# A change to a kernel

A Trainium2 kernel in raw Bass. Each change is traced through the code before it is run; then its result is given, and at the end why.

## The inputs

From the reference program:

~~~python
D_MODEL = 2048
BATCH = 1
SEQ = 512
DEPTH = 1
Q_BLOCK = 128
HEAD_WIDTH = 128
MLA_HEADS = (D_MODEL // 2) // HEAD_WIDTH
MLA_NOPE_DIM = 128
MLA_ROPE_DIM = 64
MLA_V_DIM = 128
MLA_QK_DIM = MLA_NOPE_DIM + MLA_ROPE_DIM
MLA_Q_RANK = 768
MLA_KV_RANK = 512
MLA_WIDTH = MLA_HEADS * MLA_V_DIM
FOX_HEADS = (D_MODEL // 2) // HEAD_WIDTH
FOX_HEAD_DIM = HEAD_WIDTH
FOX_WIDTH = FOX_HEADS * FOX_HEAD_DIM
D_MIX = MLA_WIDTH + FOX_WIDTH
ROPE_THETA = 10000.0
NORM_EPS = 1e-6
IN_SPLITS = (MLA_Q_RANK, MLA_KV_RANK, MLA_ROPE_DIM, MLA_WIDTH,
             FOX_WIDTH, FOX_WIDTH, FOX_WIDTH, FOX_HEADS, FOX_WIDTH)
D_IN = (MLA_Q_RANK + MLA_KV_RANK + MLA_ROPE_DIM + MLA_WIDTH
        + 4 * FOX_WIDTH + FOX_HEADS)
D_MIX_2 = D_MODEL
RMS_EPS = 1e-6
NEG_INF = -1e30
TINY = 1e-30
WIDTH_A = D_MIX_2 // 2
HEAD_DIM_A = 128
N_HEADS_A = WIDTH_A // HEAD_DIM_A
N_KV_A = 2
GROUP_A = N_HEADS_A // N_KV_A
KV_A = N_KV_A * HEAD_DIM_A
CMP_BLOCK = 32
CMP_STRIDE = 16
CMP_HIDDEN = 256
def setup_inputs(seed=0):
    out = dict(first_inputs(seed))
    for name, value in second_inputs(seed + 1).items():
        if name != "x":
            out[name + "_2"] = value
    return out
def setup_inputs(seed=0):
    import zlib
    import numpy as np
    out = dict(_drawn_inputs(seed))
    spreads = {}
    factors = {'g_q_latent': 8.0,
     'g_kv_latent': 7.053,
     'g_post': 4.019,
     'cmp_k_w1_2': 3.95,
     'cmp_k_w2_2': 3.97,
     'cmp_k_pos_2': 8.0,
     'cmp_v_pos_2': 6.965,
     'sinks_2': 27.795,
     'norm_g_2': 8.0,
     'final_g_2': 32.801}
    for name, (base, spread) in spreads.items():
        noise = np.random.default_rng([zlib.crc32(name.encode()), seed]).standard_normal(out[name].shape)
        drawn = base * np.exp(spread * noise) if base else spread * noise
        out[name] = __import__('jax').numpy.asarray(drawn.astype(out[name].dtype))
    for name, factor in factors.items():
        out[name] = (out[name] * factor).astype(out[name].dtype)
    return out
~~~

## The kernel

This version passes the check below. Parts that the changes do not touch are left out, as marked.

~~~python
import math
from contextlib import ExitStack
import concourse.bass as bass
from concourse import mybir
import numpy as np
F32 = mybir.dt.float32
F32R = mybir.dt.float32r
BF16 = mybir.dt.bfloat16
I32 = mybir.dt.int32
ALU = mybir.AluOpType
ACT = mybir.ActivationFunctionType
AX = mybir.AxisListType
S = 512
P = 128
NQ = S // P
D = 2048
KT = D // P
# ... lines 18 to 23 left out
SLOTS = 4
LEAD = 2
U_MISC = 0
# ... lines 27 to 30 left out
U_MLA = U_G6 + 4
U_OUT1 = U_MLA + 32
U_CMPIN = U_OUT1 + 32
U_KV = U_CMPIN + 8
# ... lines 35 to 47 left out
N_MLA = N_G6 + 2
N_OUT1 = N_MLA + 28
N_CMPIN = N_OUT1 + 16
# ... lines 51 to 58 left out
COL = [0, 512, 896, 1152]
CAUSAL = 1280
WROW = [0, 128, 384, 640]
WCOL = [0, 256, 512, 768]
BANDED = 896
EARLY = [10, 11, 8, 9, 0, 1, 2, 3, 4, 5, 6, 12, 13, 14, 15, 7]
# ... lines 65 to 71 stand in the diff
FIRST_BANK = {2: 0, 3: 1, 4: 2}
PRE = [32, 32, 32, 0]
SC_FOX, SC_MLA, SC_A, SC_B = 128 ** -0.5, 192 ** -0.5, 128 ** -0.5, 64 ** -0.5
class At:
    def __init__(self, base, lap=0, per=0):
        self.base, self.lap, self.per = base, lap, per
    def __call__(self, more=0):
        return self.base + more + self.lap * self.per if self.per else self.base + more
    def on(self, more):
        return At(self.base + more, self.lap, self.per)
    def slot(self):
        assert self.per % SLOTS == 0
        return self.base % SLOTS
    def round(self):
        r = self.base // SLOTS
        return r + self.lap * (self.per // SLOTS) if self.per else r
# ... lines 88 to 91 left out
def _build(nc, d, ctx):
# ... lines 93 to 95 left out
    def place(name, shape, dtype=F32, offset=None):
        size = int(np.prod(shape[1:])) * (2 if dtype == BF16 else 4)
        if offset is None:
            offset = at["next"]
            at["next"] = offset + -(-size // 32) * 32
        at[name] = offset
        assert offset + size <= base + arena, (name, offset + size - base - arena)
        return nc.alloc_sbuf_tensor_at(name, shape, dtype, offset=offset)
    raw = [place(f"raw{s}", [P, 1024]) for s in range(SLOTS)]
    wh = [place(f"wh{s}", [P, 1024], F32R) for s in range(SLOTS)]
    wl = [place(f"wl{s}", [P, 1024], F32R) for s in range(SLOTS)]
    xh = place("xh", [P, KT, S], F32R)
    xl = place("xl", [P, KT, S], F32R)
    o = place("o", [P, KT, S])
    rb = place("rb", [P, S])
    y = place("y", [P, S])
    yv = place("yv", [P, S])
    e_t = place("e_t", [P, S])
# ... lines 114 to 118 left out
    ones = place("ones", [P, P])
# ... lines 120 to 129 left out
    stage = at["next"]
    acc = place("acc", [P, S], offset=at["prob"])
    sq = [place("sq0", [P, S], offset=at["prob"] + 2048), place("sq1", [P, S], offset=at["prob"] + 4096)]
    nrm = place("nrm", [P, S], offset=at["ptl"])
    nrt = place("nrt", [P, S], offset=at["ptl"] + 2048)
    def pair(name, shape, offset=None):
# ... lines 136 to 155 left out
    ang = [e_t, y, gate]
# ... lines 157 to 161 left out
    va = pair("va", [P, NQ, P])
    qr = [place("qr_a", [P, S], F32R), place("qr_b", [P, S], F32R)]
    cosq, sinq = place("cosq", [P, S]), place("sinq", [P, S])
    rkv = place("rkv", [P, S], offset=at["prob"] + 5120)
    rq = place("rq", [P, S], offset=at["gate"])
    qb = pair("qb", [P, S], offset=at["xh"] + 12 * 2048)
# ... lines 168 to 173 stand in the diff
    vcp = place("vcp", [96, 2, P], F32R)
    gat = place("gat", [P, NQ, 24])
    kv0 = at["next"]
    def group_kv(g, where):
        def both(name, shape, first, second):
            return place(name + "_h", shape, F32R, first), place(name + "_l", shape, F32R, second)
        end = where + 4352
        last = at["ptl"] + 5120 if g else end + 10240
        ksx = both(f"ks{g}", [P, 32 + S], where, where + 2176)
        return {"ksx": ksx, "kc": [part[:, 0:32] for part in ksx], "ks": [part[:, 32:32 + S] for part in ksx],
                "kw": both(f"kw{g}", [P, S], end, end + 2048),
                "vs": both(f"vs{g}", [P, NQ, P], end + 4096, end + 6144),
                "vw": both(f"vw{g}", [P, NQ, P], end + 8192, last)}
# ... lines 187 to 202 left out
    oh = [place("oh0", [P, KT, 256], offset=kv0 + 4096), place("oh1", [P, KT, 256], offset=at["xh"])]
    xr2 = [place("xr20", [P, S], offset=kv0), place("xr21", [P, S], offset=kv0 + 2048)]
    names = [("g_pre", 16), ("g_q", QR_T), ("g_kv", KV_T), ("g_post", 16), ("g_2", 16), ("g_fin", 16),
# ... lines 206 to 210 left out
    def c(name, j=0, w=1):
        return cvec[:, cv[name][0] + j:cv[name][0] + j + w]
    def bank(name):
        return ctx.enter_context(nc.psum_tensor(name, [P, S], F32))
    sb = [bank(f"scores{i}") for i in range(4)]
    pj = [bank(f"strip{i}") for i in range(2)]
    po, px = bank("outputs"), bank("odds")
    last_bank = ((pj[N_OUT2 % 2], pj[1 - N_OUT2 % 2]), (sb[0], sb[1]))
    def sem(name):
        return ctx.enter_context(nc.semaphore(name))
    raw_full = [sem(f"raw_full{s}") for s in range(SLOTS)]
    w_hi, w_lo, w_used = sem("w_hi"), sem("w_lo"), sem("w_used")
    cvec_in, consts_in, x_in = sem("cvec_in"), sem("consts_in"), [sem(f"x_in{i}") for i in range(9)]
    pos_in, tri_in, tab2_in = sem("pos_in"), sem("tri_in"), sem("tab2_in")
    x_hi, x_lo, sq_done, sq_used = sem("x_hi"), sem("x_lo"), sem("sq_done"), sem("sq_used")
    acc_ready, sum_done, ms_done, rs_done, rb_done = (sem("acc_ready"), sem("sum_done"), sem("ms_done"),
                                                      sem("rs_done"), sem("rb_done"))
    y_done, ev_act, r_done = sem("y_done"), sem("ev_act"), sem("r_done")
    vt_done = sem("vt_done")
    s_done, nm_done, p_exp, p_norm = sem("s_done"), sem("nm_done"), sem("p_exp"), sem("p_norm")
    pn_tile = sem("pn_tile")
    pt_done, pt_hi, pt_lo, pv_done, o_done = (sem("pt_done"), sem("pt_hi"), sem("pt_lo"), sem("pv_done"),
                                              sem("o_done"))
    sc_done, pc_exp, pc_norm, ptc_done, ptc_hi, ptc_lo = (sem("sc_done"), sem("pc_exp"), sem("pc_norm"),
                                                          sem("ptc_done"), sem("ptc_hi"), sem("ptc_lo"))
    red, tab, lfs, lft, cumd, selc = sem("red"), sem("tab"), sem("lfs"), sem("lft"), sem("cumd"), sem("selc")
    krd, lat_act, cumh = sem("krd"), sem("lat_act"), sem("cumh")
    xn_in, xn_done, xn_out = sem("xn_in"), sem("xn_done"), sem("xn_out")
    xn_in2 = sem("xn_in2")
    xr1_in, x_added = sem("xr1_in"), [sem(f"x_added{i}") for i in range(4)]
    gad, hact, hdve, hpe, fin, stored = sem("gad"), sem("hact"), sem("hdve"), sem("hpe"), sem("fin"), sem("stored")
    blk_made, blk_hi, blk_lo, hid_turned = sem("blk_made"), sem("blk_hi"), sem("blk_lo"), sem("hid_turned")
    prescaled, fin_pool = sem("prescaled"), sem("fin_pool")
    kraw_in, kr_roped, kr_hi = sem("kraw_in"), sem("kr_roped"), sem("kr_hi")
    scaled, part_done = sem("scaled"), sem("part_done")
    low_out, low_in = sem("low_out"), sem("low_in")
    warm = sem("warm")
    blk_zero = sem("blk_zero")
    diag_done, spread = sem("diag_done"), sem("spread")
    four_done, raw_first, first_hi, first_lo = sem("four_done"), sem("raw_first"), sem("first_hi"), sem("first_lo")
    block = ctx.enter_context(nc.Block())
    @block.sync
    def _(sp):
        sp.dma_start(cvec[:, :n], d["cvec"]).then_inc(cvec_in, 16)
        def x_part(i):
            tiles = slice(X_PARTS[i], X_PARTS[i + 1])
            sp.dma_start(o[:, tiles, :], d["xt"][:, tiles, :]).then_inc(x_in[i], 16)
        def first_unit(u):
            sp.dma_start(raw[u % SLOTS][:, :], d["w"][u, :, :]).then_inc(raw_full[u % SLOTS], 16)
# ... lines 260 to 266 left out
        for i in range(5, 9):
            sp.wait_ge(w_lo, i - 4)
            x_part(i)
            first_unit(i - 1)
            if i == 5:
                for dst, name in ((ident, "ident"), (ones, "ones"), (identb, "identb"), (maskd, "maskd"),
                                  (maskw, "maskw"), (maskc, "maskc")):
                    sp.dma_start(dst[:, :], d[name]).then_inc(consts_in, 16)
        with sp.Fori(2, U_END // SLOTS) as r:
            for s in range(SLOTS):
                sp.wait_ge(w_lo, r * SLOTS + (s + 1 - SLOTS))
                sp.dma_start(raw[s][:, :], d["w"][bass.ds(r * SLOTS + s, 1), :, :].rearrange("a p n -> p (a n)"))\
                  .then_inc(raw_full[s], 16)
        for u in range(U_END // SLOTS * SLOTS, U_END):
            sp.wait_ge(w_lo, u + 1 - SLOTS)
            sp.dma_start(raw[u % SLOTS][:, :], d["w"][u, :, :]).then_inc(raw_full[u % SLOTS], 16)
# ... lines 283 to 291 left out
    def _(g):
        g.memset(nrt[:, :], 0.0).then_inc(warm, 1)
        g.wait_ge(x_in[1], 16)
        g.dma_start(posi[:, :], d["pos"]).then_inc(pos_in, 16)
        g.wait_ge(x_lo, KT)
        g.dma_start(sel[:, :, :], d["sel"]).then_inc(tri_in, 16)
        g.dma_start(trif[:, :], d["tri"]).then_inc(tri_in, 16)
# ... lines 299 to 317 stand in the diff
            x_is_added(j)
        xn_store(12)
        g.wait_ge(r_done, N_KVB)
        g.dma_start(cos2[:, :], d["cos_b"]).then_inc(tab2_in, 16)
        g.dma_start(sin2[:, :], d["sin_b"]).then_inc(tab2_in, 16)
# ... lines 323 to 325 left out
        with g.Fori(0, KT // 2 - 1) as i:
# ... lines 327 to 331 left out
        for hf in range(2):
            g.wait_ge(rb_done, 5 + hf)
            for j in range(POOL_TILES):
                g.tensor_tensor(oh[hf][:, j, :], o[:, j, TOKENS[hf]], rb[:, TOKENS[hf]], ALU.mult).then_inc(fin_pool, 1)
    def three(pe, out, ah, al, bh, bl, first, last, shared=False):
        pe.matmul(out, ah, bh, start=first, stop=False, skip_group_check=shared)
        pe.matmul(out, ah, bl, start=False, stop=False, skip_group_check=shared)
        return pe.matmul(out, al, bh, start=False, stop=last, skip_group_check=shared)
    def unit(pe, u, tiles, out, first, last, operand=(xh, xl), ready=None, free=None, used=True):
        s = u.slot()
        pe.wait_ge(w_lo, u(1))
        if free is not None:
            pe.wait_ge(y_done, free)
        for i, (a, b) in enumerate(tiles):
# ... lines 346 to 348 left out
            ins = three(pe, out, wh[s][:, cols], wl[s][:, cols], operand[0][:, b, :], operand[1][:, b, :],
                        first and i == 0, last and i == len(tiles) - 1)
        if used:
            ins.then_inc(w_used, 1)
    def half(pe, u, n_at, h, free, ready=None, into=None):
        unit(pe, u, [(i, 8 * h + i) for i in range(8)], (into or pj[n_at % 2])[:, :], h == 0, h == 1,
# ... lines 355 to 382 left out
    def pe_out(pe, a, vv, first=True, last=True, outs_done=None):
        if first and outs_done is not None:
            pe.wait_ge(o_done, outs_done)
        for t in range(NQ):
            pe.wait_ge(pt_lo, 4 * a + t + 1)
            cols = slice(COL[t], COL[t] + S - P * t)
            ins = three(pe, po[:, P * t:S], vv[0][:, t, :], vv[1][:, t, :], pth[:, cols], ptl[:, cols],
                        first and t == 0, last and t == NQ - 1)
        if last:
# ... lines 392 to 398 left out
    def pe_together(pe, u, n_at, steps, count, order=NATURAL, strips=(0, 1)):
        for j in steps:
            pe.wait_ge(x_lo, count + j + 1)
            for s in strips:
                at_ = At(u + 2 * (j // 8) + s)
                if j % 8 == 0:
                    pe.wait_ge(w_lo, at_(1))
                if j == 0 and n_at + s >= 2:
                    pe.wait_ge(y_done, n_at + s - 1)
                cols = slice(P * (j % 8), P * (j % 8) + P)
                ins = three(pe, pj[(n_at + s) % 2][:, :], wh[at_.slot()][:, cols], wl[at_.slot()][:, cols],
                            xh[:, order[j], :], xl[:, order[j], :], j == 0, j == KT - 1)
                if j % 8 == 7:
# ... lines 412 to 420 stand in the diff
                pe.wait_ge(first_hi, 1)
                pe.wait_ge(x_hi, 1)
                for s in range(4):
                    pe.matmul(outs[s][:, :], wh[0][:, P * s:P * s + P], xh[:, 0, :], start=True, stop=False)
                pe.wait_ge(first_lo, 1)
                for s in range(4):
                    pe.matmul(outs[s][:, :], wl[0][:, P * s:P * s + P], xh[:, 0, :], start=False, stop=False)
                pe.wait_ge(x_lo, 1)
                for s in range(4):
                    pe.matmul(outs[s][:, :], wh[0][:, P * s:P * s + P], xl[:, 0, :], start=False, stop=False)
                steps = steps[4:]
            for j, s in steps:
# ... lines 433 to 445 stand in the diff
    def pe_sum(pe, i, squares=acc):
        if i == 0:
            pe.wait_ge(sq_used, KT)
        else:
            pe.wait_ge(acc_ready, i)
        pe.matmul(px[:, :], ones[:, :], squares[:, :], start=True, stop=True).then_inc(sum_done, 1)
    def pe_token_sums(pe, i, squared):
        pe.wait_ge(acc_ready, i)
        for t in range(NQ):
            pe.matmul(px[:, t:t + 1], acc[:, P * t:P * t + P], ones[:, 0:1], start=t == 0, stop=False,
                      skip_group_check=True)
        pe.wait_ge(ev_act, squared)
        for t in range(NQ):
            ins = pe.matmul(px[:, t:t + 1], e_t[:, P * t:P * t + P], ones[:, 0:1], start=False, stop=t == NQ - 1,
                            skip_group_check=True)
        ins.then_inc(sum_done, 1)
    def pe_spread(pe, k_, banks):
        for out in banks:
            pe.wait_ge(diag_done, NQ * (k_ + 1))
            pe.matmul(out[:, :], ones[:, :], gate[:, :], start=True, stop=True).then_inc(spread, 1)
    @block.tensor
    def _(pe):
# ... lines 468 to 474 stand in the diff
            ins = pe.transpose(px[:, P * t:P * t + P], yv[:, P * t:P * t + P], ident[:, :])
        ins.then_inc(lft, 1)
        u = At(U_FOX + 7)
        pe.wait_ge(w_lo, u(1))
        for i in range(8):
# ... lines 480 to 489 left out
            ins = three(pe, pj[(N_FOX + 3) % 2][:, :], wh[u.slot()][:, cols], wl[u.slot()][:, cols], xh[:, 8 + i, :], xl[:, 8 + i, :],
                        False, i == 7)
        ins.then_inc(w_used, 1)
        def fox(h, u, n_, last):
            for s in range(8):
# ... lines 495 to 502 left out
                if not last and s == 7:
                    pe_turn_v(pe, n_(3))
                half(pe, u.on(s), n_.base + s // 2, s % 2, n_(s // 2 - 1))
        with pe.Fori(0, NHEAD - 1) as h:
# ... lines 507 to 510 left out
        with pe.Fori(0, 4) as i:
            for s in range(4):
                half(pe, At(U_LAT + s, i, 4), N_LAT + s // 2, s % 2, N_LAT - 1 + s // 2 + i * 2)
        for s in range(16, 20):
            half(pe, At(U_LAT + s), N_LAT + s // 2, s % 2, N_LAT - 1 + s // 2)
            if s == 16:
                pe_sum(pe, 1)
        half(pe, At(U_G6), N_G6, 0, N_G6 - 1)
        pe.wait_ge(ms_done, 2)
        pe_sum(pe, 2, sq[0])
# ... lines 521 to 523 left out
        def mla_unit(s, u, n_, first):
# ... lines 525 to 540 left out
            into = sb[FIRST_BANK[which]] if first and which in FIRST_BANK else pj[(which + N_G6 + 1) % 2]
            unit(pe, u.on(s), tiles, into[:, :], f, l, ready=(x_lo, KT) if first else None,
# ... lines 543 to 545 left out
        def mla(p, u, n_, steps):
# ... lines 547 to 551 left out
            else:
                pe_together(pe, U_OUT1, N_OUT1, range(8), 2 * KT - 6, EARLY, (0,))
# ... lines 554 to 556 left out
            else:
                pe_together(pe, U_OUT1, N_OUT1, range(1), 2 * KT - 6, EARLY, (1,))
# ... lines 559 to 562 left out
            else:
                pe_together(pe, U_OUT1, N_OUT1, range(1, 5), 2 * KT - 6, EARLY, (1,))
# ... lines 565 to 572 left out
            else:
                pe_together(pe, U_OUT1, N_OUT1, range(5, 8), 2 * KT - 6, EARLY, (1,))
                pe_together(pe, U_OUT1, N_OUT1, range(8, 11), 2 * KT - 6, EARLY)
# ... lines 576 to 578 left out
            else:
                pe_together(pe, U_OUT1, N_OUT1, range(11, 13), 2 * KT - 6, EARLY)
# ... lines 581 to 588 left out
        with pe.Fori(0, 3) as p:
            mla(p, At(U_MLA + 8, p, 8), At(N_MLA + 7, p, 7), True)
        mla(3, At(U_OUT1), At(N_OUT1), False)
        for steps, strips in ((range(13, 15), (0,)), (range(13, 15), (1,)), (range(15, KT), (0, 1))):
            pe_together(pe, U_OUT1, N_OUT1, steps, 2 * KT - 6, EARLY, strips)
        for s in range(4):
            half(pe, At(U_OUT1 + 4 + s), N_OUT1 + s // 2, s % 2, None, into=sb[s // 2])
        with pe.Fori(1, KT // 2 - 1) as i:
# ... lines 597 to 606 stand in the diff
            pe.wait_ge(gad, which + 1)
            for m in range(2):
                ins = pe.transpose(sb[2 + which][:, 64 * m:64 * m + 64], hid[:, P * m:P * m + P], ident[0:64, 0:64])
            ins.then_inc(hid_turned, 1)
        def w1_unit(i):
            which = i // 8
# ... lines 613 to 615 left out
            pe.wait_ge(w_lo, u(1))
            for a in range(4):
                j = 4 * (i % 8) + a
                cols = slice(256 * a, 256 * a + 256)
                pe.matmul(sb[which][:, 0:256], blkp[which][:, j, :], wh[u.slot()][:, cols], start=j == 0, stop=False)
                ins = pe.matmul(sb[which][:, 0:256], blkp[which][:, j, :], wl[u.slot()][:, cols], start=False,
                                stop=j == JB - 1)
            ins.then_inc(w_used, 1)
# ... lines 624 to 631 left out
        def gate_half(h):
            u = At(U_GA + h)
            pe.wait_ge(w_lo, u(1))
            if h == 0:
                pe.wait_ge(y_done, N_GA - 1)
            out = pj[N_GA % 2]
            for i in range(8):
                t0 = P * i
                pe.matmul(out[0:56, :], wh[u.slot()][:, t0:t0 + 56], xh[:, 8 * h + i, :], start=h == 0 and i == 0,
                          stop=False, skip_group_check=True)
                ins = pe.matmul(out[0:24, :], wh[u.slot()][:, t0:t0 + 24], xl[:, 8 * h + i, :], start=False,
                                stop=h == 1 and i == 7, skip_group_check=True)
            ins.then_inc(w_used, 1)
# ... lines 645 to 653 left out
        pe.wait_ge(w_lo, u(1))
        pe.wait_ge(r_done, N_A)
        for which in range(2):
            for m in range(2):
                cols = slice(256 * which + 128 * m, 256 * which + 128 * m + 128)
                ins = three(pe, px[:, 64 * which:64 * which + 64], wh[u.slot()][:, cols], wl[u.slot()][:, cols],
                            hidp[0][:, which, m, :], hidp[1][:, which, m, :], m == 0, m == 1)
        ins.then_inc(w_used, 1)
# ... lines 662 to 785 left out
        for steps, strips in ((range(12, 15), (0,)), (range(12, 15), (1,)), (range(15, KT), (0, 1))):
# ... lines 787 to 792 left out
        def last_strip(j, hf, steps):
            if hf == 0:
                pe.wait_ge(y_done, N_OUT2 + j - 1)
            for k_ in steps:
                u = U_END - 4 + 2 * (j - 14) + k_ // 8
                if k_ % 8 == 0:
                    pe.wait_ge(w_lo, u + 1)
# ... lines 800 to 805 left out
        def half_sums(hf):
            pe.wait_ge(acc_ready, 5 + hf)
# ... lines 808 to 810 left out
            pe.wait_ge(ev_act, N_OUT2 + KT - 4 + 2 * hf)
# ... lines 812 to 815 left out
        def half_spread(hf, banks):
            pe.wait_ge(diag_done, NQ + 2 * hf + 2)
            for out in banks:
                pe.matmul(out[:, 0:256], ones[:, :], gate[:, TOKENS[hf]], start=True, stop=True).then_inc(spread, 1)
# ... lines 820 to 830 left out
    def act_hi(a, u, cols=1024):
        s = u.slot()
        a.wait_ge(raw_full[s], (u.round() + 1) * 16)
        if u.per or u.base >= SLOTS:
            a.wait_ge(w_used, u(1 - SLOTS))
        a.activation(wh[s][:, :cols], raw[s][:, :cols], ACT.Copy).then_inc(w_hi, 1)
    def act_part(a, n_, dst, src):
        a.wait_ge(y_done, n_ + 1)
        a.activation(dst, src, ACT.Copy).then_inc(ev_act, 1)
    def act_part_v(a, turned, dst, src=px):
        a.wait_ge(vt_done, turned)
        a.activation(dst, src[:, :].rearrange("p (t d) -> p t d", t=NQ), ACT.Copy).then_inc(ev_act, 1)
    def act_gate(a, n_, src):
        a.wait_ge(y_done, n_ + 1)
        a.activation(e_t[:, :], src, ACT.Tanh, scale=0.5).then_inc(ev_act, 1)
# ... lines 846 to 861 left out
    def act_root(a, i, c0=0, c1=NQ):
        a.wait_ge(ms_done, i + 1)
        a.activation(nms[:, c0:c1], nm[:, c0:c1], ACT.Sqrt).then_inc(rs_done, 1)
    @block.scalar
    def _(a):
# ... lines 867 to 869 left out
        a.activation(wh[0][:, 0:512], raw[0][:, 0:512], ACT.Copy).then_inc(first_hi, 1)
        for j in range(KT):
            if j in X_PARTS:
                a.wait_ge(x_in[X_PARTS.index(j)], 16)
            a.activation(xh[:, j, :], o[:, j, :], ACT.Copy, scale=c("g_pre", j)).then_inc(x_hi, 1)
            if j == 0:
                a.wait_ge(raw_full[0], 16)
                a.activation(wh[0][:, 512:1024], raw[0][:, 512:1024], ACT.Copy).then_inc(w_hi, 1)
            if j >= 2:
                a.wait_ge(sq_used, j - 1)
            a.activation(sq[j % 2][:, :], o[:, j, :], ACT.Square).then_inc(sq_done, 1)
# ... lines 881 to 939 left out
        def two_strips(u, evac):
            act_hi(a, u.on(2))
            act_hi(a, u.on(3))
            evac(0)
            act_hi(a, u.on(4))
            act_hi(a, u.on(5))
            evac(1)
# ... lines 947 to 950 left out
        def lat_square(n_, src):
            a.wait_ge(y_done, n_ + 1)
            a.activation(e_t[:, :], src, ACT.Square).then_inc(ev_act, 1)
        def lat_hi(tiles):
            for j in tiles:
                g_ = c("g_q", j) if j < QR_T else c("g_kv", j - QR_T)
                a.activation(xh[:, j, :], lat[:, j, :], ACT.Copy, scale=g_).then_inc(x_hi, 1)
# ... lines 958 to 974 left out
        a.wait_ge(w_used, U_G6 + 3)
        lat_hi(range(8))
        a.wait_ge(w_used, U_G6 + 4)
        lat_hi(range(8, QR_T + KV_T))
        act_gate(a, N_G6 + 1, y[:, :])
        def mla_evacs(n_, k_):
            if k_ in (2, 6):
                return
            if k_ == 3:
                a.wait_ge(y_done, n_(3) + 1)
                a.activation(qr[0][0:64, :], y[0:64, :], ACT.Copy)
                a.activation(qr[1][64:128, :], y[64:128, :], ACT.Copy).then_inc(ev_act, 1)
# ... lines 987 to 993 left out
        u0 = At(U_MLA)
# ... lines 995 to 1006 left out
        def out_hi(tiles):
            for j in tiles:
                a.activation(xh[:, j, :], o[:, j, :], ACT.Copy).then_inc(x_hi, 1)
        def mla(p, u, n_, steps):
# ... lines 1011 to 1013 left out
            else:
                a.wait_ge(w_used, U_OUT1)
# ... lines 1016 to 1050 left out
        with a.Fori(0, 3) as p:
            mla(p, At(U_MLA + 8, p, 8), At(N_MLA + 7, p, 7), True)
        mla(3, At(U_OUT1), At(N_OUT1), False)
        out_hi(EARLY[13:15])
        for j in range(2):
            act_hi(a, At(U_OUT1 + 4 + j))
        a.wait_ge(o_done, 16)
        out_hi(EARLY[15:])
        def out_square(n_, src):
            a.wait_ge(y_done, n_ + 1)
            a.activation(e_t[:, :], src, ACT.Square).then_inc(ev_act, 1)
# ... lines 1062 to 1078 stand in the diff
            a.activation(sq[j % 2][:, :], o[:, j, :], ACT.Square).then_inc(sq_done, 1)
            if j in (5, 7, 9, 11):
                act_hi(a, At(U_CMPIN + (j + 3) // 2))
        act_hi(a, At(U_CMPIN + 8))
        act_rms(a, 4)
        act_hi(a, At(U_CMPIN + 9))
# ... lines 1085 to 1087 left out
        for g_ in range(2):
# ... lines 1089 to 1091 left out
            two_strips(At(U_KV + 4 * g_), evac)
# ... lines 1093 to 1096 left out
        def hidden_tanh(which):
            a.wait_ge(w_used, U_KVV + 12 * which + 12)
# ... lines 1099 to 1116 left out
        a.activation(gat[:, :, :], px[:, :].rearrange("p (t d) -> p t d", t=NQ)[:, :, 0:24], ACT.Tanh,
                     scale=0.5).then_inc(ev_act, 1)
# ... lines 1119 to 1122 left out
        a.wait_ge(w_used, U_W2 + 1)
# ... lines 1124 to 1130 left out
        def a_head(h, g_, u, n_, last):
# ... lines 1132 to 1163 left out
        a.activation(vbz[0][:, 1, :, 64:128], pxv[:, :, 64:128], ACT.Copy).then_inc(ev_act, 1)
# ... lines 1165 to 1206 left out
        a.wait_ge(w_used, U_OUT2 - 1)
# ... lines 1208 to 1225 left out
        for hf in range(2):
            for j in range(2):
                a.wait_ge(y_done, N_OUT2 + 15 + 2 * hf + j)
                a.activation(e_t[:, TOKENS[hf]], o[:, 14 + j, TOKENS[hf]], ACT.Square).then_inc(ev_act, 1)
            act_root(a, 5 + hf, 2 * hf, 2 * hf + 2)
            a.wait_ge(spread, 2 + 2 * hf)
            a.activation(rb[:, TOKENS[hf]], (po, sb[2])[hf][:, 0:256], ACT.Copy).then_inc(rb_done, 1)
    def lo(v_, u, cols=1024):
        s = u.slot()
        v_.wait_ge(w_hi, u(1))
        v_.tensor_tensor(wl[s][:, :cols], raw[s][:, :cols], wh[s][:, :cols].bitcast(F32), ALU.subtract)\
          .then_inc(w_lo, 1)
    def take(v_, n_, bank_, used, times, dst, done=w_used):
# ... lines 1239 to 1242 left out
    def take_rope(v_, bank_, used, cos_, sin_, half_, dst, rows=P, done=w_used):
# ... lines 1244 to 1252 left out
        v_.tensor_tensor(dst, dst, e_t[0:rows, :], ALU.add).then_inc(y_done, 1)
    def rest(v_, n_, dst, src, hi):
        v_.drain()
        v_.wait_ge(ev_act, n_ + 1)
# ... lines 1257 to 1259 left out
    def rest_v(v_, n_, pr, src=px):
        rest(v_, n_, pr[1][:, :, :], src[:, :].rearrange("p (t d) -> p t d", t=NQ), pr[0][:, :, :])
    def silu(v_, n_, dst):
        v_.drain()
        v_.wait_ge(ev_act, n_ + 1)
        v_.scalar_tensor_tensor(dst, e_t[:, :], 1.0, y[:, :], ALU.add, ALU.mult).then_inc(r_done, 1)
# ... lines 1266 to 1272 left out
    def divide(v_, i, times=None, tile_done=None):
# ... lines 1274 to 1301 left out
    def rms_ms(v_, i, width):
        v_.drain()
        v_.wait_ge(sum_done, i + 1)
        v_.tensor_scalar(nrm[:, :], px[:, :], 1.0 / width, EPS, ALU.mult, ALU.add).then_inc(ms_done, 1)
    def rms_rb(v_, i, dst):
# ... lines 1307 to 1315 left out
        v_.scalar_tensor_tensor(dst[:, :], e_t[:, :], 1.5, nrt[:, :], ALU.add, ALU.mult).then_inc(rb_done, 1)
        v_.drain()
    def token_rms(v_, i, c0=0, c1=NQ):
        r0, r1 = rinv[:, c0:c1], rinv[:, 4 + c0:4 + c1]
        v_.wait_ge(sum_done, i + 1)
        v_.tensor_scalar(nm[:, c0:c1], px[:, c0:c1], 1.0 / D, EPS, ALU.mult, ALU.add).then_inc(ms_done, 1)
# ... lines 1322 to 1334 left out
    def _(v_):
# ... lines 1336 to 1366 left out
        def x_rest(j, src, g_, count):
            v_.wait_ge(x_hi, count + j + 1)
            if g_ is None:
                v_.tensor_tensor(xl[:, j, :], src, xh[:, j, :].bitcast(F32), ALU.subtract).then_inc(x_lo, 1)
            else:
                v_.scalar_tensor_tensor(xl[:, j, :], src, g_, xh[:, j, :].bitcast(F32), ALU.mult, ALU.subtract)\
                  .then_inc(x_lo, 1)
        def square_in(j, count):
            v_.drain()
            v_.wait_ge(sq_done, count + j + 1)
            v_.tensor_tensor(acc[:, :], acc[:, :], sq[j % 2][:, :], ALU.add).then_inc(sq_used, 1)
        for j in range(KT):
# ... lines 1379 to 1381 left out
            if j == 0:
                v_.wait_ge(w_hi, 1)
                v_.tensor_tensor(wl[0][:, 512:1024], raw[0][:, 512:1024], wh[0][:, 512:1024].bitcast(F32), ALU.subtract)\
                  .then_inc(w_lo, 1)
# ... lines 1386 to 1403 left out
        v_.tensor_tensor(yv[:, :], sb[0][:, :], rb[:, :], ALU.mult).then_inc(lfs, 1)
# ... lines 1405 to 1469 left out
        def two_strips(u, evac, lows=True):
            if lows:
                lo(v_, u.on(2))
                lo(v_, u.on(3))
            evac(0, u(2))
            lo(v_, u.on(4))
            lo(v_, u.on(5))
            evac(1, u(4))
# ... lines 1478 to 1488 left out
        v_.tensor_tensor(y[0:64, :], y[0:64, :], e_t[0:64, :], ALU.add).then_inc(kr_roped, 1)
# ... lines 1490 to 1495 left out
        def lat_evac(n_, into):
            v_.drain()
            v_.wait_ge(ev_act, n_ + 1)
            v_.tensor_tensor(into[:, :], into[:, :], e_t[:, :], ALU.add).then_inc(r_done, 1)
# ... lines 1500 to 1506 left out
        v_.drain().then_inc(acc_ready, 1)
# ... lines 1508 to 1521 left out
        v_.drain().then_inc(acc_ready, 1)
# ... lines 1523 to 1543 left out
        def rest_of(n_, k_):
            if k_ == 3:
                v_.drain()
                v_.wait_ge(ev_act, n_(3) + 1)
# ... lines 1548 to 1552 left out
        n0, u0 = At(N_MLA), At(U_MLA)
# ... lines 1554 to 1577 left out
        def out_lo(steps_):
            for j in steps_:
                v_.wait_ge(x_hi, 2 * KT - 6 + j + 1)
                v_.tensor_tensor(xl[:, EARLY[j], :], o[:, EARLY[j], :], xh[:, EARLY[j], :].bitcast(F32), ALU.subtract)\
                  .then_inc(x_lo, 1)
        def mla(p, u, n_, steps, first=False):
# ... lines 1584 to 1632 left out
            else:
# ... lines 1634 to 1636 left out
                v_.memset(acc[:, :], 0.0)
# ... lines 1638 to 1641 left out
        with v_.Fori(1, 3) as p:
            mla(p, At(U_MLA + 8, p, 8), At(N_MLA + 7, p, 7), True)
        mla(3, At(U_OUT1), At(N_OUT1), False)
        out_lo(range(15, KT))
        def add_square(n_):
            v_.drain()
            v_.wait_ge(ev_act, n_)
            v_.tensor_tensor(acc[:, :], acc[:, :], e_t[:, :], ALU.add).then_inc(r_done, 1)
# ... lines 1650 to 1655 stand in the diff
                    v_.drain().then_inc(r_done, 1)
                else:
                    add_square(N_OUT1 + 1 + first + j + i * 2)
                if last and j == 0:
                    v_.drain().then_inc(acc_ready, 1)
            return evac
        for j in range(2):
            out1(0, 0)(j, U_OUT1 + 3 + j)
        two_strips(At(U_OUT1 + 4), out1(2, 0, banks=sb[0:2]))
        with v_.Fori(1, KT // 2 - 2) as i:
# ... lines 1666 to 1699 stand in the diff
        rms_ms(v_, 4, D)
        rms_rb(v_, 4, rb)
        v_.wait_ge(tab2_in, 32)
        v_.tensor_tensor(cos2[:, :], cos2[:, :], rb[:, :], ALU.mult)
        v_.tensor_tensor(sin2[:, :], sin2[:, :], rb[:, :], ALU.mult)
        lo(v_, At(U_CMPIN + 9))
        def take_cmp(j):
            b = sb[j]
            used, done = (j + 4, four_done) if j < 3 else (U_CMPIN + 8, w_used)
            if j < 2:
                take_rope(v_, b, used, cos2, sin2, 64, cmp_in[0][:, j, :], done=done)
            else:
                take(v_, None, b, used, rb, cmp_in[1][:, j - 2, :], done=done)
# ... lines 1713 to 1721 left out
        def blocks(i):
# ... lines 1723 to 1725 left out
            for g_ in range(2):
                src = cmp_in[i // 2][:, g_, :].rearrange("p (c j) -> p c j", j=16)
                ins = v_.tensor_tensor(blk[:, :, 32 * g_:32 * g_ + NCMP],
                                       src[:, jh:jh + NCMP, :].rearrange("p c j -> p j c"),
                                       pos[:, 16 * jh:16 * jh + 16].unsqueeze(2).to_broadcast([P, 16, NCMP]), ALU.add)
# ... lines 1731 to 1737 left out
        for g_ in range(2):
# ... lines 1739 to 1743 left out
            two_strips(At(U_KV + 4 * g_), evac, lows=g_ > 0)
# ... lines 1745 to 1749 left out
        def hidden_sum(which):
            v_.wait_ge(low_out, which + 1)
            v_.tensor_tensor(hsum[:, :], hsum[:, :], sb[which][0:64, 0:256], ALU.add).then_inc(low_in, 1)
            v_.drain()
            v_.wait_ge(hact, 2 * which + 1)
            v_.scalar_tensor_tensor(hid[:, :], hide[:, :], 1.0, hsum[:, :], ALU.add, ALU.mult).then_inc(gad, 1)
        def lo_gate(h):
            s = (U_GA + h) % SLOTS
            v_.wait_ge(w_hi, U_GA + h + 1)
# ... lines 1759 to 1761 left out
            v_.tensor_copy(tiles[0][:, :, 32:56], tiles[1][:, :, 0:24].bitcast(F32)).then_inc(w_lo, 1)
# ... lines 1763 to 1782 left out
        v_.wait_ge(w_used, U_GA + 2)
# ... lines 1784 to 1787 left out
        v_.tensor_tensor(yv[0:24, :], yv[0:24, :], e_t[0:24, :], ALU.add).then_inc(y_done, 1)
        v_.wait_ge(ev_act, N_GA + 1 - 4)
        v_.tensor_scalar(gat[:, :, :], gat[:, :, :], 1.0, 0.5, ALU.add, ALU.mult).then_inc(r_done, 1)
# ... lines 1791 to 1870 left out
        v_.wait_ge(ev_act, N_KVB + 2 - 4)
# ... lines 1872 to 1949 left out
        def out2(first, i, banks=(pj[N_OUT2 % 2], pj[1 - N_OUT2 % 2])):
            def evac(j, used):
                v_.drain()
                v_.wait_ge(xn_in if j == 0 else xn_in2, 16 * (first // 2 + 1) + i * 16)
                v_.wait_ge(w_used, used)
# ... lines 1955 to 1973 left out
        for hf in range(2):
# ... lines 1975 to 1978 left out
            v_.wait_ge(ev_act, N_OUT2 + KT - 4 - 1 + 2 * hf)
            v_.tensor_tensor(acc[:, TOKENS[hf]], acc[:, TOKENS[hf]], e_t[:, TOKENS[hf]], ALU.add)
            v_.drain().then_inc(acc_ready, 1)
# ... lines 1982 to 2113 left out
~~~

## The check

Each version is built for the chip and then run in the instruction-level simulator with its race detector on. The run must end, and the outputs must be finite and agree with the reference within bounds. A version can fail by a data race, a semaphore race, a deadlock, NaN or inf, wrong values, a read of memory that it has not written, or a refusal by the build. The simulator fills memory that was never written with NaN and refuses most reads of bytes that still belong to an earlier tile.

## Change 1, to the kernel above

~~~diff
--- before.py
+++ after.py
@@ -65,7 +65,7 @@
 NATURAL = list(range(KT))
 X_PARTS = [0, 1, 2, 4, 6, 8, 10, 12, 14, KT]
 POOL_TILES = 5
-WARM_FIRST, WARM_MID = 4, 6
+WARM_FIRST, WARM_MID, ADDED = 4, 2, 3
 STORES = ((5, 7), (7, 9), (0, 2), (9, 11), (11, 13), (2, 4), (13, 15), (4, 5), (15, 16))
 TOKENS = (slice(0, 256), slice(256, 512))
 MLA_TILES = [6, 4, 4, 3, 3, 6, 4, 4]
@@ -168,6 +168,7 @@
     kb = pair("kb", [P, S], offset=at["xh"] + 14 * 2048)
     vb = (place("vb_h", [P, NQ, P], F32R, at["pth"] + 5120), place("vb_l", [P, NQ, P], F32R, at["ptl"] + 5120))
     xr1 = place("xr1", [P, 2, S], offset=at["y"])
+    xr1c = place("xr1c", [P, 1, S], offset=stage + 8192)
     at["next"] = stage
     cos2 = place("cos2", [P, S])
     sin2 = place("sin2", [P, S])
@@ -299,19 +300,20 @@
         g.wait_ge(o_done, 16)
         g.memset(blk[:, :, :], 0.0).then_inc(blk_zero, 1)
         g.dma_start(xr1[:, :, :], d["xt"][:, 0:2, :]).then_inc(xr1_in, 16)
+        g.dma_start(xr1c[:, :, :], d["xt"][:, 2:3, :]).then_inc(xr1_in, 16)
         g.dma_start(cos2[:, :], d["cos_a"]).then_inc(tab2_in, 16)
         g.dma_start(sin2[:, :], d["sin_a"]).then_inc(tab2_in, 16)
         def x_is_added(j):
-            g.wait_ge(x_added[j % 4], 16 * (j // 4 + (j % 4 >= 2)))
+            g.wait_ge(x_added[j % 4], 16 * (j // 4 + (j % 4 >= ADDED)))
         def xn_store(k0):
             g.dma_start(d["xn"][:, k0:k0 + 4, :], o[:, k0:k0 + 4, :]).then_inc(xn_out, 16)
-        for j in range(2, KT):
-            if j >= 6:
+        for j in range(ADDED, KT):
+            if j >= ADDED + 4:
                 x_is_added(j - 4)
-            g.wait_ge(scaled, j - 1)
+            g.wait_ge(scaled, j + 1 - ADDED)
             g.dma_start(o[:, j, :], d["xt"][:, j, :], accum_op=ALU.add).then_inc(x_added[j % 4], 16)
             if j == 7:
-                g.wait_ge(xn_done, 2)
+                g.wait_ge(xn_done, ADDED)
             if j in (7, 11, 15):
                 xn_store(j - 7)
         for j in range(12, KT):
@@ -412,9 +414,25 @@
                     ins.then_inc(w_used, 1)
     def pe_four(pe, u0, count, outs, summed, halved=False):
         for u in range(8):
-            if u == summed[1]:
-                pe_sum(pe, summed[0])
             steps = [(2 * u + a, s) for a in range(2) for s in range(4)]
+            slot = (u0 + u) % SLOTS
+            if not halved and u < 7:
+                pe.wait_ge(w_hi, u0 + u + 1)
+                for j in (2 * u, 2 * u + 1):
+                    at_ = 512 * (j % 2)
+                    pe.wait_ge(x_hi, count + j + 1)
+                    for s in range(4):
+                        pe.matmul(outs[s][:, :], wh[slot][:, at_ + P * s:at_ + P * s + P], xh[:, j, :],
+                                  start=j == 0, stop=False)
+                    pe.wait_ge(w_lo, u0 + u + 1)
+                    for s in range(4):
+                        pe.matmul(outs[s][:, :], wl[slot][:, at_ + P * s:at_ + P * s + P], xh[:, j, :],
+                                  start=False, stop=False)
+                    pe.wait_ge(x_lo, count + j + 1)
+                    for s in range(4):
+                        ins = pe.matmul(outs[s][:, :], wh[slot][:, at_ + P * s:at_ + P * s + P], xl[:, j, :],
+                                        start=False, stop=False)
+                steps = []
             if u == 7:
                 steps = [(2 * u + a, s) for s in range(4) for a in range(2)]
             if halved and u == 0:
@@ -433,13 +451,12 @@
                 if s == 0:
                     pe.wait_ge(x_lo, count + j + 1)
                     pe.wait_ge(w_lo, u0 + u + 1)
-                slot = (u0 + u) % SLOTS
                 cols = slice(512 * (j % 2) + P * s, 512 * (j % 2) + P * s + P)
                 ins = three(pe, outs[s][:, :], wh[slot][:, cols], wl[slot][:, cols], xh[:, j, :], xl[:, j, :],
                             j == 0, j == KT - 1)
                 if j == KT - 1 and s < 3:
                     ins.then_inc(four_done, 1)
-                if halved and j == KT - 1 and s == 0:
+                if j == KT - 1 and s == summed[1]:
                     pe.wait_ge(consts_in, 16 * 6)
                     pe_sum(pe, summed[0])
             ins.then_inc(w_used, 1)
@@ -468,7 +485,7 @@
         pe.wait_ge(warm, 1)
         for i in range(WARM_FIRST):
             pe.matmul(px[:, :], nrt[:, 0:P], nrt[:, :], start=True, stop=True)
-        pe_four(pe, U_MISC, 0, sb, halved=True, summed=(0, 8))
+        pe_four(pe, U_MISC, 0, sb, halved=True, summed=(0, 0))
         half(pe, At(U_FOX + 6), N_FOX + 3, 0, None)
         pe.wait_ge(lfs, 1)
         for t in range(NQ):
@@ -597,10 +614,12 @@
             for s in range(4):
                 half(pe, At(U_OUT1 + 4 + s, i, 4), N_OUT1 + s // 2, s % 2, N_OUT1 + 1 + s // 2 + i * 2)
         pe_token_sums(pe, 3, N_OUT1 + KT)
+        for i in range(2):
+            pe.matmul(sb[3][:, :], ones[:, :], rb[:, :], start=True, stop=True)
         pe_spread(pe, 0, (po,))
         for i in range(WARM_MID):
             pe.matmul(px[:, :], ones[:, :], gate[:, :], start=True, stop=True)
-        pe_four(pe, U_CMPIN, 3 * KT - 6, sb, summed=(4, 7))
+        pe_four(pe, U_CMPIN, 3 * KT - 6, sb, summed=(4, 1))
         for s in range(8):
             half(pe, At(U_KV + s), N_KV + s // 2, s % 2, (N_KV - 4 if s < 4 else N_KV - 1 + s // 2))
         def turn_hidden(which):
@@ -1062,17 +1081,25 @@
         a.activation(nms[:, 8:9], c("invf"), ACT.Sqrt)
         for j in range(2):
             out_square(N_OUT1 + j, o[:, j, :])
-        with a.Fori(0, KT // 2 - 1) as i:
+        with a.Fori(0, KT // 2 - 2) as i:
             two_strips(At(U_OUT1 + 4, i, 4), lambda j: out_square(
                 N_OUT1 + 2 + j + i * 2, o[:, bass.ds(2 * i + 2 + j, 1), :].rearrange("p a n -> p (a n)")))
+        def last_square(j):
+            if j == 0:
+                out_square(N_OUT1 + KT - 2, o[:, KT - 2, :])
+                return
+            a.wait_ge(acc_ready, 3)
+            a.wait_ge(w_used, U_CMPIN)
+            a.activation(e_t[:, :], pj[1 - N_OUT1 % 2][:, :], ACT.Square).then_inc(ev_act, 1)
+        two_strips(At(U_CMPIN - 4), last_square)
+        act_root(a, 3)
         act_hi(a, At(U_CMPIN + 2))
         act_hi(a, At(U_CMPIN + 3))
-        act_root(a, 3)
         for j in range(KT):
-            if j < 2:
+            if j < ADDED:
                 a.wait_ge(xn_done, j + 1)
             else:
-                a.wait_ge(x_added[j % 4], 16 * (j // 4 + (j % 4 >= 2)))
+                a.wait_ge(x_added[j % 4], 16 * (j // 4 + (j % 4 >= ADDED)))
             a.activation(xh[:, j, :], o[:, j, :], ACT.Copy, scale=c("g_2", j)).then_inc(x_hi, 1)
             if j >= 2:
                 a.wait_ge(sq_used, KT + j - 1)
@@ -1650,6 +1677,8 @@
         def out1(first, i, last=False, banks=(pj[N_OUT1 % 2], pj[1 - N_OUT1 % 2])):
             def evac(j, used):
                 v_.drain()
+                if last and j == 1:
+                    v_.wait_ge(ev_act, N_OUT1 + KT)
                 v_.wait_ge(w_used, used)
                 v_.tensor_copy(o_at(first + j + i * 2), banks[j][:, :]).then_inc(y_done, 1)
                 if last and j == 1:
@@ -1666,34 +1695,47 @@
             two_strips(At(U_OUT1 + 4, i, 4), out1(2, i))
         two_strips(At(U_CMPIN - 4), out1(14, 0, True))
         token_rms(v_, 3)
-        v_.memset(acc[:, :], 0.0)
-        lo(v_, At(U_CMPIN + 2))
-        lo(v_, At(U_CMPIN + 3))
         v_.wait_ge(spread, 1)
         def scale_tile(j):
             ins = v_.scalar_tensor_tensor(o[:, j, :], o[:, j, :], c("g_post", j), po[:, :], ALU.mult, ALU.mult)
-            if j >= 2:
+            if j >= ADDED:
                 ins.then_inc(scaled, 1)
         def residual(j):
             v_.drain()
-            v_.tensor_tensor(o[:, j, :], o[:, j, :], xr1[:, j, :], ALU.add).then_inc(xn_done, 1)
+            v_.wait_ge(xr1_in, 16 if j < 2 else 32)
+            v_.tensor_tensor(o[:, j, :], o[:, j, :], xr1[:, j, :] if j < 2 else xr1c[:, 0, :], ALU.add)\
+              .then_inc(xn_done, 1)
+        def new_rest(j):
+            x_rest(j, o[:, j, :], c("g_2", j), 3 * KT - 6)
         scale_tile(0)
-        v_.wait_ge(xr1_in, 16)
         residual(0)
-        scale_tile(2)
         scale_tile(1)
-        x_rest(0, o[:, 0, :], c("g_2", 0), 3 * KT - 6)
         residual(1)
         scale_tile(3)
-        for j in range(KT):
-            if j + 4 < KT:
-                scale_tile(j + 4)
-            if j:
-                x_rest(j, o[:, j, :], c("g_2", j), 3 * KT - 6)
-            if j:
-                square_in(j - 1, KT)
-            if j in (5, 7, 9, 11):
-                lo(v_, At(U_CMPIN + (j + 3) // 2))
+        new_rest(0)
+        scale_tile(2)
+        residual(2)
+        new_rest(1)
+        scale_tile(4)
+        new_rest(2)
+        v_.wait_ge(sq_done, KT + 2)
+        v_.tensor_tensor(acc[:, :], sq[0][:, :], sq[1][:, :], ALU.add).then_inc(sq_used, 2)
+        scale_tile(5)
+        new_rest(3)
+        lo(v_, At(U_CMPIN + 2))
+        scale_tile(6)
+        square_in(2, KT)
+        new_rest(4)
+        scale_tile(7)
+        lo(v_, At(U_CMPIN + 3))
+        square_in(3, KT)
+        for j in range(5, KT):
+            if j + 3 < KT:
+                scale_tile(j + 3)
+            new_rest(j)
+            square_in(j - 1, KT)
+            if j in (6, 8, 10, 12):
+                lo(v_, At(U_CMPIN + j // 2 + 1))
         square_in(KT - 1, KT)
         v_.drain().then_inc(acc_ready, 1)
         lo(v_, At(U_CMPIN + 8))
~~~

### Trace

1. Hunks in diff order.
 - Constants: `WARM_MID` goes from 6 to 2, and `ADDED = 3` is new.
 - Placement: `xr1c` is [P,1,S], 2048 bytes at `stage + 8192`.
 - Pool queue: a second DMA on `xr1_in` is added, and the accumulate loop starts at tile 3 (`scaled`, `x_added`, `xn_done`).
 - `pe_four`: hi/lo matmuls are split for `not halved and u < 7`, and the sum's place is now `summed[1]`.
 - First call: `summed=(0, 0)`.
 - Tensor queue: two warming matmuls write `sb[3]`, and the second call uses `summed=(4, 1)`.
 - Scalar queue: the `Fori` loses one trip, `last_square` is new, and `act_root(a, 3)` moves earlier.
 - `out1`: the last copy gains a wait on `ev_act`.
 - Vector queue: the `acc` memset is removed, and scale, residual, rest and square are reordered.

2. Pool loop, `scaled`. `g.wait_ge(scaled, j + 1 - ADDED)` gives 1 at j=3, 6 at j=8 and 13 at j=15. On Vector, tiles 3 and up increment, in the order 3, 4, 5, 6, 7, then 8 to 15 from `scale_tile(j + 3)`, j=5..12. Tile 2 is scaled after tile 3 but does not increment. The k-th increment is tile k+2, so each wait names the right tile.

3. `x_added`, with the term `16 * (j // 4 + (j % 4 >= ADDED))`. Tile 3 is on semaphore 3 at 16; tile 4 on semaphore 0 at 16; tile 6 on semaphore 2 at 16 (tile 2 no longer uses it); tile 7 on semaphore 3 at 32; tile 15 at 64. From j=7, `x_is_added(j - 4)` drains the earlier DMA on the same semaphore before the next is issued, so only one is in flight per semaphore. The store at j=7 covers tiles 0 to 3: `g.wait_ge(xn_done, ADDED)` covers 0, 1 and 2, and `x_is_added(3)` covers 3. This closes.

4. `xr1_in`. Pool issues, in succession and with no wait between:
`g.dma_start(xr1[:, :, :], d["xt"][:, 0:2, :]).then_inc(xr1_in, 16)`
`g.dma_start(xr1c[:, :, :], d["xt"][:, 2:3, :]).then_inc(xr1_in, 16)`.
Vector's readers are `v_.wait_ge(xr1_in, 16 if j < 2 else 32)`. Can the 16 be reached without the first DMA being complete? Each DMA adds its 16 as separate +1s from the engines that carry it. The Trainium skill's DMA page says that when two DMAs in flight share one semaphore, the later one's early engine completions can fill the count of a wait meant for the earlier, and asks for one semaphore per in-flight slot. It also says that completion is not ordered by issue. With, say, 10 increments from `xr1` and 6 from `xr1c`, the value is 16 while part of `xr1` has not landed, and `residual(0)` reads `xr1[:, 0, :]`.

5. Does another wait make the 16 safe? Before `residual(0)` Vector waits for `spread` 1, which depends on Tensor and Scalar work, not on Pool's DMA. That makes early arrival likely in time but orders nothing against `xr1_in`. `scaled` flows from Vector to Pool. Pool's own waits after the two DMAs come too late for this one. In contrast, of the printed pairs that share a semaphore, the first on `tab2_in`, for cos/sin, is read with `v_.wait_ge(tab2_in, 32)`, the full count; `x_in` has nine separate semaphores; and `x_added` is paced as in step 3. Before the change `xr1_in` had one printed DMA and a wait of 16. So the wait for 16 can now be met by either DMA's increments. The wait for 32 is sound.

6. `xr1c` bytes. `cos2`, `sin2`, `vcp` and `gat` take stage+0 to 5504, so `kv0` is stage+5504 and `xr1c` spans kv0+2688 to kv0+4736. If group 0 starts at `kv0`, its `ksx` parts overlap this, but they are written in the later KV phase, after `residual(2)`. What the MLA phase kept there, and where `blk` lies, are in lines left out. The guard `g.wait_ge(o_done, 16)` stands before it, as for `cos2`. No finding rests here.

7. `pe_four` from `U_CMPIN`. Unit 0 waits `w_hi`, `x_hi`, `w_lo` and `x_lo` for tiles 0 and 1; start is only at j==0 per bank, one group per bank of `sb[0..3]`. The new loop sets `ins`, so `ins.then_inc(w_used, 1)` fires once per unit with `steps = []`. Unit 7 uses the old path, j=14 and 15, stop at 15, `four_done` for s<3. `slot` is set before the halved branch. In the halved call s==0 carries the sum as before.

8. Could unit waits cycle? Scalar's `act_hi(U_CMPIN + 4)` at j=5 waits for unit 0, which needs only tiles 0 and 1. Vector's `lo` for +2 and +3 follows `new_rest(3)` and `scale_tile(7)`; units 1 and 0 do not need them. `lo` at j=6, 8, 10, 12 gives +4 to +7, matching Scalar's j=5, 7, 9, 11. Unit 7 sums at s==1 on `acc_ready` 4, which Vector raises after square 15 without needing unit 7. It closes.

9. Squares. Scalar at j=2 waits `sq_used` KT+1; the pair add raises it from KT to KT+2 after `sq_done` KT+2. Scalar at j=3 needs KT+2, and at j=4 KT+3 from `square_in(2)`, which precedes `new_rest(4)`. `x_hi` j is issued before that wait, so no cycle. The `acc` overwrite follows `spread` 1, which Tensor raises after the token sums read `acc`.

10. `last_square(1)`. Scalar waits `acc_ready` 3 and `w_used` `U_CMPIN`, then squares the strip in PSUM. Vector waits `ev_act` N_OUT1+KT before its copy of that bank, so the two reads do not meet in one bank. `acc_ready` 3 comes from j==0 and its drain, before Vector's new wait. `e_t` has been consumed by the previous `add_square` by then. The loop's 6 trips cover tiles 2 to 13; tiles 14 and 15 are outside.

11. Warming on `sb[3]`: `ones` and `rb` are F32 tiles written long before (`rb` is already an operand of the early `yv` product), and `rms_rb(v_, 4, rb)` comes later, behind `sum_done`. `pe_four` then restarts `sb[3]` on the same queue, where matmuls run in order. No fault.

12. Weighing. Steps 7 to 11 leave no printed fault; step 6 is undecided by the printed lines. The one finding is in steps 4 and 5: the wait for 16 on `xr1_in` with two 16-increment DMAs in flight. It holds on every schedule as an unordered wait, whether or not stale bytes are in fact read. The forecast is a semaphore race at `residual(0)`; a data race on `xr1` is its other face, and a pass is possible only if the detector treats Pool's two DMAs as ordered.

Verdict before the run: it fails with a semaphore race (chance of passing: 20 in 100).

### Result

The version failed with a semaphore race.

~~~text
SemaphoreRace: DVE (I-8057) waits for semaphore $163 xr1_in >= 16, which can be met by Pool (I-300) (incremented it to 16) and also by Pool (I-301) (incremented it to 32): on hardware the wait may pass after either.
~~~

## Trying a fix

Steps 4 and 5 found this fault: DVE I-8057 waits for `xr1_in` (semaphore $163) at 16, and Pool I-300 and I-301 can each meet it. A repair must tie each tile's wait to its own DMA. A separate semaphore for `xr1c` does so and keeps tile 0's early start.

~~~diff
--- before.py
+++ after.py
@@ -240,4 +240,5 @@
     xn_in2 = sem("xn_in2")
     xr1_in, x_added = sem("xr1_in"), [sem(f"x_added{i}") for i in range(4)]
+    xr1c_in = sem("xr1c_in")
     gad, hact, hdve, hpe, fin, stored = sem("gad"), sem("hact"), sem("hdve"), sem("hpe"), sem("fin"), sem("stored")
     blk_made, blk_hi, blk_lo, hid_turned = sem("blk_made"), sem("blk_hi"), sem("blk_lo"), sem("hid_turned")
@@ -301,5 +302,5 @@
         g.memset(blk[:, :, :], 0.0).then_inc(blk_zero, 1)
         g.dma_start(xr1[:, :, :], d["xt"][:, 0:2, :]).then_inc(xr1_in, 16)
-        g.dma_start(xr1c[:, :, :], d["xt"][:, 2:3, :]).then_inc(xr1_in, 16)
+        g.dma_start(xr1c[:, :, :], d["xt"][:, 2:3, :]).then_inc(xr1c_in, 16)
         g.dma_start(cos2[:, :], d["cos_a"]).then_inc(tab2_in, 16)
         g.dma_start(sin2[:, :], d["sin_a"]).then_inc(tab2_in, 16)
@@ -1703,5 +1704,5 @@
         def residual(j):
             v_.drain()
-            v_.wait_ge(xr1_in, 16 if j < 2 else 32)
+            v_.wait_ge(xr1_in if j < 2 else xr1c_in, 16)
             v_.tensor_tensor(o[:, j, :], o[:, j, :], xr1[:, j, :] if j < 2 else xr1c[:, 0, :], ALU.add)\
               .then_inc(xn_done, 1)
~~~

Each semaphore now receives exactly one DMA's 16, so both waits stand for their full transfer. Tiles 0 and 1 depend only on `xr1`, and tile 2 only on `xr1c`. The printed semaphores number about a hundred, so one more fits. The remaining risk is a fault the first one hid, chiefly the bytes of `xr1c` at `stage + 8192`, whose other tenants are partly in lines left out. The reordered queues otherwise close. Chance of passing: 83 in 100.

The patched version passed the check.

The run confirms that the wait for 16 on `xr1_in` was the only fault that this check reports; the patched version was not run on a chip. The patch cures it: each of `xr1_in` and `xr1c_in` counts one DMA. It gives up no overlap and no part of the change, and costs one more semaphore. The try's words that a repair must tie each tile's wait to its own DMA are too strict: a wait for 32 before all three tiles would also count both DMAs in full, but it would hold tiles 0 and 1 until `xr1c` has landed. The forecast's doubt about the bytes at `stage + 8192` rested on left-out lines; the check reports no fault there.

## Why change 1 failed

The deciding rule is on the Trainium skill's DMA page: each participating engine posts its own +1, so among the values of a semaphore only the full count of all DMAs in flight on it shows that a given one has landed. Before the change `xr1_in` had one printed DMA, so its 16 was the full count. A chip would be exposed too: `residual(0)` could add stale `xr1` bytes (not run on a chip).

The trace in hindsight. Step 4 decided it, with step 5 showing that `spread` orders nothing against the DMAs and that the printed wait on `tab2_in` is for the full 32 of its first pair.

False words: step 6's "its `ksx` parts overlap this". With group 0 at `kv0`, the high part ends at kv0+2176, below the start of `xr1c` at kv0+2688; only the low part and the start of `kw0_h` overlap it. This does not touch the finding.

Step 6 rested on left-out lines; the patched version keeps `xr1c` at `stage + 8192` and passes, so in the simulator that doubt is settled. The same pass bears out the conclusions of steps 7 to 11 there. Step 12 left open whether the detector orders Pool's two DMAs; the message shows that it does not.

To carry over. When a change adds a second DMA to a semaphore that already has a reader, check whether any wait is for less than the full count of all DMAs in flight on it; such a wait can be raised to that full count, or the later DMA can be issued only after a wait for the earlier one's full count, or each DMA can be given its own semaphore.
